# A change to a kernel

A Trainium2 kernel in Tile. Each change is traced through the code before it is run; then its result is given, and at the end why.

## The inputs

From the reference program:

~~~python
D_MODEL = 2048
BATCH = 1
SEQ = 128
DEPTH = 1
DEC_BATCH = 1
DEC_SEQ = 256
PAST_LEN = 128
GRID_W = 64
HEAD_DIM = 128
W_A = D_MODEL // 4
W_B = D_MODEL // 4
W_C = D_MODEL // 4
W_D = D_MODEL // 4
N_HEADS_A = W_A // HEAD_DIM
N_HEADS_B = W_B // HEAD_DIM
N_GROUPS_D = 4
GROUP_D = W_D // N_GROUPS_D
POOL_WINDOWS = (2, 4, 8, 16)
CHUNK_A = 64
CHUNK_B = 128
CONV_W = 3
D_FF = 5632
EPS = 1e-6
SPLIT_SIZES = (W_A,) * 5 + (W_B,) * 2 + (W_C,) * 3 + (W_D,)
D_IN = sum(SPLIT_SIZES)
SPLIT_POINTS = [int(v) for v in np.cumsum(SPLIT_SIZES)[:-1]]
kernel_name = 'hymba_style_diffusion_hgrn2_sgu_conv_pool_step'
_first_inputs = setup_inputs
_narrow_inputs = setup_inputs
~~~

The reference program's inputs, by name, type and shape:

~~~text
x_prompt: float32 [1, 128, 2048]
x_sample: float32 [1, 256, 2048]
c: float32 [1, 2048]
state_hgrn: float32 [1, 1, 2, 4, 128, 128]
c_ctx: float32 [2048]
w_ada: float32 [1, 2048, 12288]
b_ada: float32 [1, 12288]
norm_mix: float32 [1, 2048]
norm_ffn: float32 [1, 2048]
w_in: float32 [1, 2048, 5632]
lb_logits: float32 [1, 2, 512]
hgrn_norm: float32 [1, 512]
sgu_norm: float32 [1, 512]
w_sgu: float32 [1, 4, 128, 128]
b_sgu: float32 [1, 4, 128]
w_conv_c: float32 [1, 3, 512]
w_pool: float32 [1, 4, 128, 128]
pool_scale: float32 [1, 512]
w_out: float32 [1, 2048, 2048]
w_up: float32 [1, 2048, 11264]
w_conv_ffn: float32 [1, 3, 11264]
w_down: float32 [1, 5632, 2048]
norm_final: float32 [2048]
~~~

## The kernel

This version passes the check below. Parts that the changes do not touch are left out, as marked.

~~~python
import numpy as np
import concourse.bass as bass
import concourse.tile as tile
from concourse import mybir
from concourse._compat import with_exitstack
F32 = mybir.dt.float32
F32R = mybir.dt.float32r
U8 = mybir.dt.uint8
AF = mybir.ActivationFunctionType
ALU = mybir.AluOpType
PSUM = bass.MemoryType.PSUM
P = 128
D = 2048
KD = D // P
T = 384
TP = 128
TS = 256
NG = 3
D_FF = 5632
GRID_W = 64
EPS = 1e-6
RANGES = ((0, TP, 0), (TP, T, 1))
WINDOWS = (2, 4, 8, 16)
LEVELS = (1, 2, 4, 8, 16, 32, 64)
PAD = 8
PW = PAD + TP + 2 * PAD + TS + PAD
OFF = (PAD, PAD + TP + 2 * PAD)
W_V, W_GBV, W_U, W_DX, W_CC, W_CH, W_CB, W_H0 = range(8)
N_WIN = 11
DUOS = ((W_V, W_GBV), (W_U, W_DX))
ROUNDS = ((0, 2), (2, 6), (6, 16))
ADA_PE = ((3, (0, 1)), (4, (0,)))
ADA_LAST = (4, (1,))
ADA_DVE = ((2, (0, 1, 2, 3)), (5, (0, 1, 2, 3)))
START = ((), ((1,), (2,)), ((3, 4), (5, 6), (7,)))
WARM = (6, 8)
START_DVE = (3,)
PE_PER_DVE = 1.0
RATE2 = 1.1
PARTS = ((0, 16), (16, 14), (30, 14))
SMALLS = (
    ("c", 32), ("norm_mix", 16), ("norm_ffn", 16), ("norm_final", 16), ("b_ada", 96),
    ("hgrn_norm", 4), ("sgu_norm", 4), ("pool_scale", 4), ("lb", 8),
    ("wcc", 12), ("wcf", 264),
)
T_DMA = 1.46
TABLES = (AF.Silu, AF.Sigmoid, AF.Gelu_apprx_tanh, AF.Exp, AF.Sqrt)
T_MM = 0.165
T_MM512 = 0.218
class Engine:
    def __init__(self, eng, pipe, key, fixed, slow, fast, quick):
        self._e, self._p, self._k = eng, pipe, key
        self._f, self._s, self._q, self._quick = fixed, slow, fast, quick
    table = None
    def __getattr__(self, name):
        f = getattr(self._e, name)
        if name == "dma_start":
            return f
        rate = self._q if name in self._quick else self._s
        def call(*args, **kw):
            out = kw["out"] if "out" in kw else args[0]
            n = 1
            for d in out.shape[1:]:
                n *= d
            cost = self._f + rate * n
            if name == "activation":
                cost += 0.09 * any(not isinstance(kw.get(x, 0.0), float) for x in ("scale", "bias"))
                func = kw.get("func", args[2])
                if func in TABLES and func != self.table:
                    self.table, cost = func, cost + 1.28
            self._p.book(self._k, cost)
            return f(*args, **kw)
        return call
class Pipe:
    def __init__(self, nc, pools, look_dma, look_split, backlog):
        self.nc = nc
        self.V = Engine(nc.vector, self, "d", 0.075, 1.04e-3, 0.52e-3, ("tensor_copy", "tensor_scalar"))
        self.S = Engine(nc.scalar, self, "a", 0.1, 0.83e-3, 0.83e-3, ())
        self.pools = pools
        self.LD, self.LS = look_dma, look_split
        self.backlog = backlog
        self.chunks = []
        self.threads = []
        self.now = 0.0
        self.clock = {"d": 0.0, "a": 0.0, "q": 12.0}
        self.end = 0.0
    def add(self, **chunk):
        self.chunks.append(chunk)
    def book(self, key, cost):
        self.clock[key] = max(self.clock[key], self.now) + cost
        self.end = max(self.end, self.clock[key])
    def dma(self, c):
        raw = self.pools["raw" if c.get("spare") is None else "spare"].tile([P, 1024], F32, tag="raw", name="raw")
        self.nc.sync.dma_start(raw, c["src"])
        c["raw"] = raw
        self.clock["q"] = max(self.clock["q"], self.now) + T_DMA
        c["there"] = self.clock["q"] + 2.0
    def split(self, c):
        if not c.get("split", True):
            return 0
        def gen():
            c["hi"] = self.pools["hi"].tile([P, 1024], F32R, tag="hi", name="whi")
            c["lo"] = self.pools["lo"].tile([P, 1024], F32R, tag="lo", name="wlo")
            self.S.copy(c["hi"], c["raw"])
            yield
            self.V.tensor_sub(c["lo"], c["raw"], c["hi"].bitcast(F32))
# ... lines 107 to 111 left out
    hold = True
    def spawn(self, gen, delay=0.0):
        self.threads.append([gen, self.clock[delay] + 0.1 if isinstance(delay, str) else self.now + delay])
    def start(self, gen):
        self.spawn(gen)
        self.step(self.threads[-1])
    def step(self, th):
        self.end = self.now
        try:
            wait = next(th[0])
        except StopIteration:
            self.threads.remove(th)
            if th[0] in self.splits:
                self.splits.remove(th[0])
            return False
        th[1] = self.clock[wait] + 0.1 if isinstance(wait, str) else max(self.end, self.now) + (wait or 0.1)
        return True
    def run_threads(self):
        for th in list(self.threads):
            own = th[0] in self.splits
            if own and self.hold:
                continue
            while th in self.threads and th[1] <= self.now and (own or max(self.clock["d"], self.clock["a"]) - self.now < self.backlog):
                self.step(th)
    def finish(self, gen=None):
        while True:
            left = [th for th in self.threads if gen is None or th[0] is gen]
            if not left:
                return
            for th in left:
                while self.step(th):
                    pass
    def run(self):
# ... lines 145 to 148 left out
        for i in range(-1, n):
            while loaded < n:
                if "early" in self.chunks[loaded]:
                    loaded += 1
                    continue
                first = self.chunks[loaded].get("spare")
                if first is not None and i < first:
                    break
                if first is None and sum(c.get("spare") is None for c in self.chunks[i + 1:loaded]) >= self.LD:
                    break
                self.dma(self.chunks[loaded])
                loaded += 1
            while nxt < loaded and ahead < self.LS + (i >= 0):
                ahead += self.split(self.chunks[nxt])
                nxt += 1
            if i < 0:
                continue
            c = self.chunks[i]
            ahead -= c.get("split", True)
            if c.get("pre"):
                c["pre"]()
            if self.now < c["there"]:
                self.now = c["there"]
                self.run_threads()
            if c.get("gen"):
                self.finish(c["gen"])
            for cost in c["mm"](c):
                self.now += cost
                self.run_threads()
            self.chunks[i] = c = {"spare": c.get("spare")}
@with_exitstack
def trunk(ctx, tc, a, o):
    nc = tc.nc
    const = ctx.enter_context(tc.tile_pool(name="const", bufs=1))
    wp = ctx.enter_context(tc.tile_pool(name="wp", bufs=1))
    sp = ctx.enter_context(tc.tile_pool(name="sp", bufs=20))
    hp = ctx.enter_context(tc.tile_pool(name="hp", bufs=1))
    tmp = ctx.enter_context(tc.tile_pool(name="tmp", bufs=2))
    psa = ctx.enter_context(tc.tile_pool(name="psa", bufs=4, space=PSUM))
    psm = ctx.enter_context(tc.tile_pool(name="psm", bufs=4, space=PSUM))
    class WPool:
        def __init__(self, bufs):
            self.bufs = bufs
        def tile(self, *args, **kw):
            return wp.tile(*args, bufs=self.bufs, **kw)
    class Spare:
        def tile(self, shape, dtype, tag, name):
            return sp.tile(shape, dtype, tag="s", name=name)
    pipe = Pipe(nc, {"spare": Spare(), "raw": WPool(5), "hi": WPool(3), "lo": WPool(3)}, 5, 2, 2.5)
    V, S, G, PE, SY = pipe.V, pipe.S, nc.gpsimd, nc.tensor, nc.sync
    def slot(name, dtype=F32, shape=(P, 4, T)):
        return sp.tile(list(shape), dtype, tag="s", name=name)
    def row_tile(name):
        return tmp.tile([P, T], F32, name=name, tag="t", bufs=3)
    def wide(name):
        return hp.tile([P, 512], F32, name=name, tag="v2", bufs=4)
    def pair(name):
        return hp.tile([P, 2, T], F32, name=name, tag="kq", bufs=6)
    def acc(name):
        return psa.tile([P, 512], F32, tag="acc", name=name)
    def misc(name):
        return psm.tile([P, 512], F32, tag="m", name=name)
    def pe(cost, out, *args, **kw):
        PE.matmul(out, *args, **kw)
        pipe.now += cost
    n_small = sum(n for _, n in SMALLS)
    x = [slot(f"x{i}") for i in range(4)]
    sm = const.tile([P, n_small], F32, name="sm")
    posr = const.tile([P, 32], F32, name="posr")
    pos = wide("pos")
    misc_c = const.tile([P, 2 * P], F32, name="misc_c")
    def load_x(i, t, q):
        q.dma_start(t, a["xT"][i * 512:(i + 1) * 512].rearrange("(k p) t -> p k t", p=P))
# ... lines 222 to 232 left out
    at, off = {}, 0
    for name, n in SMALLS:
        at[name] = sm[:, off:off + n]
# ... lines 236 to 240 left out
    eps = const.tile([P, 1], F32, name="eps")
    G.memset(eps, EPS)
    warm = const.tile([P, 1], F32, name="warm")
    mhalf = const.tile([P, 4], F32, name="mhalf")
    G.memset(mhalf, -0.5)
    masks = const.tile([P, 8, P], U8, name="masks")
    mix = {}
    sqacc = const.tile([P, T], F32, name="sqacc")
    mods = const.tile([P, 6, KD, 2], F32, name="mods")
    def late_constants():
        lower_bounds()
        for i in range(2):
            m = wide("mload")
            G.dma_start(m, a["masks"][:, 512 * i:512 * (i + 1)])
            V.tensor_copy(masks[:, 4 * i:4 * i + 4].rearrange("p l t -> p (l t)"), m)
    def mixer_weights():
        t = slot("mixw", shape=(P, 12, P))
        mix["wsT"], mix["wpl"], mix["bsg"] = t[:, 0:4], t[:, 4:8], t[:, 8:12]
        G.dma_start(mix["wsT"], a["w_sguT"].rearrange("h s p -> s h p"))
        G.dma_start(mix["wpl"], a["w_pool"].rearrange("g i o -> i g o"))
        G.dma_start(mix["bsg"], a["b_sgu"].rearrange("(o n) -> o n", o=1).to_broadcast([P, 512]).rearrange("q (h p) -> q h p", h=4))
    def mixer_state():
        mix["st0"] = slot("st0", shape=(P, 8, P))
        G.dma_start(mix["st0"], a["state"].rearrange("d h k v -> k (d h) v"))
    lb8 = at["lb"]
    lbt = const.tile([P, 4, 8], F32, name="lbt")
    lb, omlb = lbt[:, 0], lbt[:, 1]
    def lower_bounds():
        V.tensor_max(lbt[:, 0], lb8, lb8)
        V.tensor_sub(lbt[:, 1], lb8, lbt[:, 0])
        S.activation(lbt[:, 2], lbt[:, 1], AF.Exp)
        V.reciprocal(lbt[:, 3], lbt[:, 2])
        V.tensor_mul(lbt[:, 2], lbt[:, 2], lbt[:, 3])
        V.tensor_sub(lb, lbt[:, 2], lbt[:, 2])
        V.tensor_scalar(out=omlb, in0=lb, scalar1=-1.0, scalar2=1.0, op0=ALU.mult, op1=ALU.add)
    pick = const.tile([P, 64], F32, name="pick")
    G.memset(pick, 0.0)
    G.memset(pick[:, 31:32], 1.0)
    svp = const.tile([P, 64], F32, name="svp")
# ... lines 280 to 283 left out
    def mean_square_rows(ps, sq):
        for g in range(NG):
            pe(0.21, ps[:, g:g + 1], sq[:, g * P:(g + 1) * P], one1, start=True, stop=True)
    def rstd_of(ps, n, count, name):
        r = tmp.tile([P, n], F32, name=f"{name}_r")
        V.tensor_scalar(out=r, in0=ps[:, 0:n], scalar1=1.0 / count, scalar2=EPS, op0=ALU.mult, op1=ALU.add)
        q = tmp.tile([P, n], F32, name=f"{name}_q")
        G.tensor_tensor(out=q, in0=r, in1=mhalf[:, 0:n], op=ALU.pow)
        return q
    def diags(q):
        out = []
        for g in range(NG):
            dg = tmp.tile([P, P], F32, name="dg", bufs=3)
            V.tensor_scalar(out=dg, in0=ident, scalar1=q[:, g:g + 1], scalar2=None, op0=ALU.mult)
            out.append(dg)
        return out
    def broadcast_rows(dst, dgs):
        for g in range(NG):
            pe(0.22, dst[:, g * P:(g + 1) * P], ones, dgs[g], start=True, stop=True)
    bc1 = tmp.tile([P, T], F32, name="bc1", bufs=1)
    def add_pos(xt, i, pos, posr):
        lat = xt[:, :, TP:T].rearrange("p k (r c) -> p k r c", c=GRID_W)
        if i < 2:
            add = posr[:, 16 * i:16 * i + 16].rearrange("p (k c) -> p k c", c=4).unsqueeze(3).to_broadcast([P, 4, 4, GRID_W])
        else:
            add = pos[:, 256 * (i - 2):256 * (i - 1)].rearrange("p (k c) -> p k c", c=GRID_W).unsqueeze(2).to_broadcast([P, 4, 4, GRID_W])
        for k in range(4):
            V.tensor_add(lat[:, k], lat[:, k], add[:, k])
    n1 = {}
    def input_squares(i):
        add_pos(x[i], i, pos, posr)
        n1[i] = slot("sq0")
        for k in range(0, 4, 2):
            S.activation(n1[i][:, k:k + 2], x[i][:, k:k + 2], AF.Square)
    def keep_warm(n):
        ps = misc("ps_warm")
        for _ in range(n):
            PE.matmul(ps[:, 0:2 * P], ident, misc_c, start=True, stop=True)
    def input_pairs(i):
        V.tensor_add(n1[i][:, 0:2], n1[i][:, 0:2], n1[i][:, 2:4])
    def input_sums(i):
        if i == 0:
            n1["ps"] = misc("ps_n1")
        for k in range(2):
            PE.matmul(n1["ps"][:, 0:T], ones, n1[i][:, k], start=i == 0 and k == 0, stop=i == 3 and k == 1)
    def input_norm():
        v1 = row_tile("v1")
        S.activation(v1, n1["ps"][:, 0:T], AF.Sqrt, bias=eps, scale=1.0 / D)
        V.reciprocal(bc1, v1)
    def columns(ps, n, place):
        tr = tmp.tile([P, 8, 32], F32, name="tr")
        V.transpose(tr[:, 0:n].rearrange("p j c -> p (j c)"), ps[:, 0:32 * n])
        j0 = 0
        for i, k0, m in place:
            dst = mods[:, i, k0:k0 + m]
            V.tensor_add(dst, tr[:, j0:j0 + m, 0:2], b_ada[:, i, k0:k0 + m].unsqueeze(2).to_broadcast([P, m, 2]))
            if i in (1, 4):
                nm = at["norm_mix" if i == 1 else "norm_ffn"][:, k0:k0 + m]
                V.scalar_tensor_tensor(out=dst, in0=dst, scalar=1.0, in1=nm.unsqueeze(2).to_broadcast([P, m, 2]), op0=ALU.add, op1=ALU.mult)
            j0 += m
    ada_ps = {}
    def ada_pe(src, key, k0, nk, place, then=None):
        w = 256 // nk
        def mm(c):
            if k0 == 0:
                ada_ps[key] = misc("ps_ada")
            ps = ada_ps[key]
            raw = c["raw"].rearrange("p (k s n) -> p k s n", k=nk, s=4)
            for k in range(k0, k0 + nk):
                for s in range(4):
                    PE.matmul(ps[32 * s:32 * s + 32, 0:w], svp[:, 2 * k:2 * k + 32], raw[:, k - k0, s], start=k == 0, stop=k == KD - 1, tile_position=(0, 32 * s))
                yield 0.07 + w * 0.00167
            if k0 + nk == KD:
                def later():
                    columns(ada_ps.pop(key), w // 32, place)
                    yield
                    if then:
                        then()
                pipe.spawn(later(), 0.2)
        return dict(src=src, mm=mm, split=False)
    def ada_mod_pe(i, halves=(0, 1)):
        return [ada_pe(a["w_ada_pe"][i - 2, h, k], (i, h), k, 1, [(i, 8 * h, 8)]) for h in halves for k in range(KD)]
    ada_acc, pending, ada_done = {}, [], {}
    def ada_dve(src, key, k2, place, then=None):
        def mm(c):
            raw = c["raw"].rearrange("p (k n) -> p k n", k=2)
            if k2 == 0:
                while len(pending) > 1:
                    pipe.finish(pending.pop(0))
                ada_acc[key] = [wide("aacc0"), wide("aacc1")]
            t = ada_acc[key]
            for kk in range(2):
                k = 2 * k2 + kk
                for v in range(2):
                    if k == 0:
                        V.tensor_scalar(out=t[v], in0=raw[:, kk], scalar1=sv[:, k, v:v + 1], scalar2=None, op0=ALU.mult)
                    else:
                        V.scalar_tensor_tensor(out=t[v], in0=raw[:, kk], scalar=sv[:, k, v:v + 1], in1=t[v], op0=ALU.mult, op1=ALU.add)
            if k2 == 7:
                def later():
                    ps = misc("ps_mod")
                    for v in range(2):
                        for s in range(4):
                            PE.matmul(ps[32 * s:32 * s + 32, 0:P], pick[:, 31 - v:63 - v], t[v][:, s * P:(s + 1) * P], start=v == 0, stop=v == 1, tile_position=(0, 32 * s))
                    pipe.now += 0.56
                    yield 0.4
                    columns(ps, 4, place)
                    yield
                    if then:
                        then()
                pending.append(later())
                ada_done[key] = pending[-1]
                pipe.spawn(pending[-1], "d")
            yield 0.0
        return dict(src=src, mm=mm, split=False)
    def ada_mod_dve(i, q4s):
        return [ada_dve(a["w_ada_dve"][i - 2, q4, k2], (i, q4), k2, [(i, 4 * q4, 4)]) for q4 in q4s for k2 in range(8)]
    def mm_a(out, wh, wl, xh, xl, first, last):
        PE.matmul(out, wh, xh, start=first, stop=False)
        PE.matmul(out, wh, xl, start=False, stop=False)
        PE.matmul(out, wl, xh, start=False, stop=last)
    def mm_b(out, xh, xl, wh, wl, first, last):
        PE.matmul(out, xh, wh, start=first, stop=False)
        PE.matmul(out, xh, wl, start=False, stop=False)
        PE.matmul(out, xl, wh, start=False, stop=last)
    def split_affine(src, hi, lo, A, B, bc):
        t = row_tile("ht")
        V.tensor_mul(t, src, bc)
        yield
        for t0, t1, v in RANGES:
            S.activation(t[:, t0:t1], t[:, t0:t1], AF.Identity, scale=A[:, v:v + 1], bias=B[:, v:v + 1])
        S.copy(hi, t)
        yield
        V.tensor_sub(lo, t, hi.bitcast(F32))
    hh, hl = [None] * 4, [None] * 4
    def h_slots(i, name):
        hh[i] = slot(f"{name}h{i}", F32R)
        hl[i] = slot(f"{name}l{i}", F32R)
    h_done, h_queue, h_workers = set(), [], []
    def h_worker():
        while h_queue:
            yield from h_make(h_queue.pop(0))
        h_workers.pop()
    def h_make(j):
        if j % 4 == 0:
            h_slots(j // 4, "h")
        parts = split_affine(x[j // 4][:, j % 4], hh[j // 4][:, j % 4], hl[j // 4][:, j % 4], mods[:, 1, j], mods[:, 0, j], bc1)
        if j == 0:
            yield next(parts)
            pipe.hold = False
            pipe.finish(pipe.splits[0])
        yield from parts
        h_done.add(j)
    z = {}
    yh, yl = [None] * 4, [None] * 4
    def y_slots(i):
        yh[i] = slot(f"yh{i}", F32R)
        yl[i] = slot(f"yl{i}", F32R)
    def need_h(n):
        while not all(k in h_done for k in range(n)):
            for th in list(pipe.threads):
                if th in pipe.threads and th[0] not in pipe.splits:
                    pipe.step(th)
    def win_shape(grp):
        return (NG, 512) if grp in (W_V, W_GBV) else (4, T)
    def win_product(grp, out, m, k, hi, lo, first, last):
        w = slice(m * P, (m + 1) * P)
        xh, xl = hh[k // 4][:, k % 4], hl[k // 4][:, k % 4]
        if grp in (W_V, W_GBV):
            mm_b(out, xh[:, w], xl[:, w], hi, lo, first, last)
            return 3 * T_MM512
        mm_a(out[:, 0:T], hi[:, w], lo[:, w], xh, xl, first, last)
        return 3 * T_MM
    def win_duo(i, k):
        def mm(c):
            need_h(k + 1)
            for n, grp in enumerate(DUOS[i]):
                n_acc, width = win_shape(grp)
                if k == 0:
                    z[grp] = slot(f"z{grp}", shape=(P, n_acc, width))
                for m in range(n_acc):
                    t = acc("acc0")
                    s = slice(512 * n, 512 * n + 512)
                    yield win_product(grp, t, m, k, c["hi"][:, s], c["lo"][:, s], True, True)
                    (ev_add if k else ev_first)(z[grp], m, t[:, 0:width])
        return dict(src=a["w_in_1"][i, k], mm=mm)
    def win_group(grp, rnd, evac):
        k_lo, k_hi = ROUNDS[rnd]
        n_acc, width = win_shape(grp)
        accs = []
        out = []
        for k0 in range(k_lo, k_hi, 2):
            def pre(k0=k0):
                if rnd < 2 or grp == 0:
                    need_h(k0 + 2)
                if rnd == 2 and k0 == k_lo:
                    if grp == 0:
                        mixer_weights()
                    if grp == W_CC:
                        late_constants()
                    if grp == W_CB:
                        mixer_state()
            def mm(c, k0=k0):
                if k0 == k_lo:
                    accs.extend(acc(f"acc{m}") for m in range(n_acc))
                    if rnd == 0:
                        z[grp] = slot(f"z{grp}", shape=(P, n_acc, width))
                hi = c["hi"].rearrange("p (k n) -> p k n", k=2)
                lo = c["lo"].rearrange("p (k n) -> p k n", k=2)
                for m in range(n_acc):
                    for kk in range(2):
                        yield win_product(grp, accs[m], m, k0 + kk, hi[:, kk], lo[:, kk], k0 + kk == k_lo, k0 + kk == k_hi - 1)
                    if k0 + 2 == k_hi:
                        evac(z[grp], m, accs[m][:, 0:width])
            out.append(dict(src=a["w_in"][grp, k0 // 2], mm=mm, pre=pre))
        return out
    def ev_first(zt, m, t):
        S.copy(zt[:, m], t)
    def ev_add(zt, m, t):
        V.tensor_add(zt[:, m], t, zt[:, m])
    def ev_gbv(zt, m, t):
        ev_add(zt, m, t)
        if m == NG - 1:
            pipe.spawn(sgu_norm(zt), "d")
    def sgu_norm(zt):
        ms = tmp.tile([P, 4], F32, name="ms")
        for g in range(NG):
            S.activation(zt[:, g], zt[:, g], AF.Gelu_apprx_tanh)
            yield False
        for g in range(NG):
            S.activation(wide("junk"), zt[:, g], AF.Square, accum_out=ms[:, g:g + 1])
            yield False
        yield "a"
        q = rstd_of(ms, NG, 512, "sg")
        yield 0.9
        for g in range(NG):
            S.activation(zt[:, g], zt[:, g], AF.Copy, scale=q[:, g:g + 1])
            yield False
    def ev_u(zt, m, t):
        ev_add(zt, m, t)
        if m == 3:
            pipe.spawn(sgu(zt), "d")
    def sgu(u):
        for h in range(4):
            S.activation(u[:, h], u[:, h], AF.Gelu_apprx_tanh)
            yield False
        gb = z.pop(W_GBV)
        for h in range(4):
            ps = misc("ps_sgu")
            for g in range(NG):
                pe(0.22, ps[:, g * P:(g + 1) * P], gb[:, g, h * P:(h + 1) * P], mix["wsT"][:, h], start=True, stop=True)
            yield
            t = row_tile("sgt").rearrange("p (g t) -> p g t", g=NG)
            V.scalar_tensor_tensor(out=t, in0=ps[:, 0:T].rearrange("p (g t) -> p g t", g=NG), scalar=at["sgu_norm"][:, h:h + 1],
                                   in1=mix["bsg"][:, h].unsqueeze(1).to_broadcast([P, NG, P]), op0=ALU.mult, op1=ALU.add)
            V.tensor_mul(u[:, h], t.rearrange("p g t -> p (g t)"), u[:, h])
            yield
    def ev_dx(zt, m, t):
        ev_add(zt, m, t)
        if m == 3:
            pipe.spawn(pool(z.pop(W_DX)), "d")
    def pool(d):
        inv = slot("inv")
        G.dma_start(inv.rearrange("p m t -> p (m t)"), a["invcnt"].rearrange("(o n) -> o n", o=1).to_broadcast([P, 4 * T]))
        yield 3.0
        y_slots(3)
        for m in range(4):
            w = WINDOWS[m]
            pad = wide("padx")
            G.memset(pad[:, 0:PW], 0.0)
            for (t0, t1, v) in RANGES:
                S.copy(pad[:, OFF[v]:OFF[v] + t1 - t0], d[:, m, t0:t1])
            yield
            cur, nxt, step = pad, wide("pads"), 1
            while step < w:
                n = PW - 2 * step + 1
                V.tensor_add(nxt[:, 0:n], cur[:, 0:n], cur[:, step:step + n])
                cur, nxt, step = nxt, cur, 2 * step
                yield
            for (t0, t1, v) in RANGES:
                s0 = OFF[v] - w // 2
                V.tensor_mul(nxt[:, t0:t1], cur[:, s0:s0 + t1 - t0], inv[:, m, t0:t1])
            V.tensor_sub(d[:, m], nxt[:, 0:T], d[:, m])
            yield
            ps = misc("ps_pool")
            pe(0.65, ps[:, 0:T], mix["wpl"][:, m], d[:, m], start=True, stop=True)
            sc = at["pool_scale"][:, m:m + 1]
            S.activation(yh[3][:, m], ps[:, 0:T], AF.Identity, scale=sc)
            yield
            V.scalar_tensor_tensor(out=yl[3][:, m], in0=ps[:, 0:T], scalar=sc, in1=yh[3][:, m].bitcast(F32), op0=ALU.mult, op1=ALU.subtract)
            yield
    def conv3(dst, src, w, m):
        for (t0, t1, v) in RANGES:
            V.scalar_tensor_tensor(out=dst[:, t0 + 1:t1], in0=src[:, t0:t1 - 1], scalar=w[:, m, 0:1], in1=dst[:, t0 + 1:t1], op0=ALU.mult, op1=ALU.add)
            V.scalar_tensor_tensor(out=dst[:, t0:t1 - 1], in0=src[:, t0 + 1:t1], scalar=w[:, m, 2:3], in1=dst[:, t0:t1 - 1], op0=ALU.mult, op1=ALU.add)
    def ev_ch(zt, m, t):
        ev_add(zt, m, t)
        V.tensor_mul(z[W_CC][:, m], z[W_CC][:, m], zt[:, m])
        S.activation(zt[:, m], z[W_CC][:, m], AF.Copy, scale=wcc[:, m, 1:2])
        if m == 3:
            pipe.spawn(conv(z[W_CC], zt), "a")
    def conv(cc, yc):
        for m in range(4):
            conv3(yc[:, m], cc[:, m], wcc, m)
            yield
        z.pop(W_CC)
    def ev_cb(zt, m, t):
        ev_add(zt, m, t)
        if m == 3:
            def mul():
                yc = z[W_CH]
                for m in range(4):
                    V.tensor_mul(yc[:, m], yc[:, m], zt[:, m])
                    yield
                z.pop(W_CB)
            pipe.spawn(mul(), "d")
    def ev_head(zt, m, t, hd):
        ev_add(zt, m, t)
        if m == 3:
            pipe.spawn(hgrn(zt, hd), "d")
    so = o["state"]
    def hgrn(zt, hd):
        z.pop(W_H0 + hd)
        vt, st0 = z[W_V], mix["st0"]
        Q, F, B = zt[:, 0], zt[:, 1], zt[:, 2]
        for d, y in enumerate((F, B)):
            S.activation(y, y, AF.Sigmoid)
        yield False
        for d, y in enumerate((F, B)):
            c = 4 * d + hd
            S.activation(y, y, AF.Identity, scale=omlb[:, c:c + 1], bias=lb[:, c:c + 1])
        S.activation(zt[:, 3], zt[:, 3], AF.Silu)
        yield
        wk = slot("hw")
        Vf, Vb, Uf, Ub = wk[:, 0], wk[:, 1], wk[:, 2], wk[:, 3]
        kq = pair("kq")
        KM, QM = kq[:, 0], kq[:, 1]
        S.activation(Vf, F, AF.Copy, scale=-1.0, bias=1.0)
# ... lines 622 to 628 left out
        def products(km, qm):
            ps = misc("ps_sc")
            for g in range(NG):
                s = slice(g * P, (g + 1) * P)
                pe(0.22, ps[:, s], km[:, s], qm[:, s], start=True, stop=True)
            return ps
        def merge(ps, lev):
            V.copy_predicated(sc, masks[:, lev].unsqueeze(1).to_broadcast([P, NG, P]), ps[:, 0:T].rearrange("p (g t) -> p g t", g=NG))
        def halves(ap, b):
            v = ap.rearrange("p (n two b) -> p n two b", two=2, b=b)
            return v[:, :, 0], v[:, :, 1]
# ... lines 640 to 713 left out
        V.tensor_sub(yl[0][:, hd], osb, yh[0][:, hd].bitcast(F32))
    def merge_streams(main, side, rate):
        due, side = 0.0, list(side)
        for c in main:
            pipe.add(**c)
            due += rate
            while due >= 1.0 and side:
                pipe.add(**side.pop(0))
                due -= 1.0
        return side
    def rounds(rnd, evac):
        if rnd:
            return [c for g in range(N_WIN) for c in win_group(g, rnd, evac)]
        out = [c for g in range(N_WIN) if g not in sum(DUOS, ()) for c in win_group(g, rnd, evac)]
        out.insert(1, win_duo(0, 1))
        out.insert(3, win_duo(1, 1))
        return out
    def make_h(js):
        h_queue.extend(js)
        for _ in range(min(2 - len(h_workers), len(js))):
            h_workers.append(1)
            pipe.spawn(h_worker())
    def ada_first(j):
        place = [(0, j, 1), (1, j, 1)]
        return [dict(ada_pe(a["w_ada_0"][j, k4], (0, -j), 4 * k4, 4, place, lambda: make_h((j,))), spare=-1) for k4 in range(4)]
    def ada_start(j2):
        def then():
            make_h((2 * j2, 2 * j2 + 1))
        place = [(0, 2 * j2, 2), (1, 2 * j2, 2)]
        if j2 in START_DVE:
            return [ada_dve(a["w_ada_1"][j2 - 1, k2], (0, j2), k2, place, then) for k2 in range(8)]
        return [ada_pe(a["w_ada_1"][j2 - 1, k2], (0, j2), 2 * k2, 2, place, then) for k2 in range(8)]
    for rnd, (k0, k1) in enumerate(ROUNDS):
        ada = [c for j2s in START[rnd] for cs in zip(*[ada_start(j2) for j2 in j2s]) for c in cs]
        if rnd == 0:
            t0, t1, d0, d1 = ada_first(0), ada_first(1), win_duo(0, 0), win_duo(1, 0)
            for i, c in enumerate(t0 + [d0, t1[0], d1] + t1[1:]):
                c["early"] = i
            side = t0 + [d0] + t1 + [d1]
        else:
            main = rounds(rnd - 1, ev_first if rnd == 1 else ev_add)
            side = merge_streams(main, ada, len(ada) / (len(main) - 1.0))
        for c in side:
            pipe.add(**c)
    evs = {W_V: ev_add, W_GBV: ev_gbv, W_U: ev_u, W_DX: ev_dx, W_CC: ev_add, W_CH: ev_ch, W_CB: ev_cb}
    last = []
    for g in range(N_WIN):
        last += win_group(g, 2, evs.get(g) or (lambda zt, m, t, hd=g - W_H0: ev_head(zt, m, t, hd)))
    side_dve = [c for i, q4s in ADA_DVE if i == 2 for c in ada_mod_dve(i, q4s)]
    side_pe = [c for i, hs in ADA_PE for c in ada_mod_pe(i, hs)]
    mixed, due = [], 0.0
    while side_dve or side_pe:
        if side_dve:
            mixed.append(side_dve.pop(0))
        due += PE_PER_DVE
        while due >= 1.0 and side_pe:
            mixed.append(side_pe.pop(0))
            due -= 1.0
        if not side_dve:
            mixed += side_pe
            side_pe = []
    side2 = merge_streams(last, mixed, RATE2)
    x2, sq_left, FF = [None] * 4, [], {}
    def load_pos():
        P2["pos"] = wide("pos2")
        G.dma_start(P2["pos"], a["pos_c"].rearrange("p k c -> p (k c)"))
    P2 = {}
    def x_pos(i):
        add_pos(x2[i], i, P2["pos"], posr)
        yield
    def residual(t, m, gi):
        pipe.finish(ada_done[gi, m // 4])
        if gi == 2:
            pipe.finish(P2[m // 4])
        for t0, t1, v in RANGES:
            V.scalar_tensor_tensor(out=x2[m // 4][:, m % 4, t0:t1], in0=t[:, t0:t1], scalar=mods[:, gi, m, v:v + 1],
                                   in1=x2[m // 4][:, m % 4, t0:t1], op0=ALU.mult, op1=ALU.add)
    def squares(m):
        def gen():
            xt = x2[m // 4][:, m % 4]
            if m == 0:
                S.activation(sqacc, xt, AF.Square)
                return
            sq = row_tile("sq")
            S.activation(sq, xt, AF.Square)
            yield
            V.tensor_add(sqacc, sqacc, sq)
            sq_left.pop()
        if m:
            sq_left.append(m)
        pipe.spawn(gen(), "d")
    def split_y(i, src):
        y_slots(i)
        for m in range(4):
            S.copy(yh[i][:, m], src[:, m])
            yield
            V.tensor_sub(yl[i][:, m], src[:, m], yh[i][:, m].bitcast(F32))
    def wout_group(q4, ks, first, last):
        accs = []
        out = []
        for n, k0 in enumerate(ks):
            def pre(n=n):
                if first and q4 == 0:
                    if n == 0:
                        for i, src in ((2, W_CH), (1, W_U)):
                            P2["y", i] = split_y(i, z.pop(src))
                            pipe.spawn(P2["y", i])
                        load_pos()
                    if n in (2, 4):
                        pipe.finish(P2["y", 3 - n // 2])
                if first and n == 2:
                    x2[q4] = slot(f"xr{q4}")
                    load_x(q4, x2[q4], G)
                    P2[q4] = x_pos(q4)
                    pipe.spawn(P2[q4], 6.0)
                if last and q4 == 0 and n == 0:
                    pipe.finish()
                    z.pop(W_V)
            def mm(c, n=n, k0=k0):
                if n == 0:
                    accs.extend(acc(f"acc{m}") for m in range(4))
                hi = c["hi"].rearrange("p (k n) -> p k n", k=2)
                lo = c["lo"].rearrange("p (k n) -> p k n", k=2)
                for m in range(4):
                    w = slice(m * P, (m + 1) * P)
                    for kk in range(2):
                        k = k0 + kk
                        mm_a(accs[m][:, 0:T], hi[:, kk, w], lo[:, kk, w], yh[k // 4][:, k % 4], yl[k // 4][:, k % 4],
                             n == 0 and kk == 0, n == len(ks) - 1 and kk == 1)
                        yield 3 * T_MM
                    if n == len(ks) - 1:
                        residual(accs[m], 4 * q4 + m, 2)
                        if last:
                            squares(4 * q4 + m)
            out.append(dict(src=a["w_out"][q4, k0 // 2], mm=mm, pre=pre))
        return out
    main = [c for q4 in range(4) for c in wout_group(q4, (12, 14, 8, 10, 4, 6), True, False)]
    side2 = merge_streams(main, side2, len(side2) / 22.0)
    for c in side2:
        pipe.add(**c)
    room = len(pipe.chunks)
    for q4 in range(4):
        for c in wout_group(q4, (0, 2), False, True):
            pipe.add(**c)
    last_mm = pipe.chunks[-1]["mm"]
    def then_norm(c):
        yield from last_mm(c)
        FF["norm"] = norm_h2()
        pipe.spawn(FF["norm"])
    pipe.chunks[-1]["mm"] = then_norm
    for c in ada_mod_pe(*ADA_LAST):
        pipe.add(**dict(c, spare=room))
    gh, gl = {}, {}
    def norm_rows():
        while sq_left:
            yield 0.3
        ps = misc("ps_n2")
# ... lines 871 to 881 left out
    def norm_h2():
        h_done.clear()
        yield from norm_rows()
        bc_ps, bc = FF["bc"]
        def rest(k0):
            for k in range(k0, KD, 2):
                if hh2[k // 4] is None:
                    h_slots(k // 4, "h2")
                    hh2[k // 4] = True
                yield from split_affine(x2[k // 4][:, k % 4], hh[k // 4][:, k % 4], hl[k // 4][:, k % 4], mods[:, 4, k], mods[:, 3, k], bc_ps[:, 0:T] if k < 2 else bc)
                h_done.add(k)
        hh2 = [None] * 4
        for k0 in range(2):
            pipe.spawn(rest(k0))
    def g_slots(n):
        for i in range((n + 3) // 4):
            gh[i] = slot(f"gh{i}", F32R)
            gl[i] = slot(f"gl{i}", F32R)
    def up_group(part, i):
        b0, kb = PARTS[part][0] + 2 * i, 2 * i
        accs = []
        out = []
        for k2 in range(8):
            def pre(k2=k2):
                if k2 == 0 and i == 0:
                    if part == 0:
                        pipe.finish(FF["norm"])
                    g_slots(PARTS[part][1])
                if part == 0 and i == 0:
                    need_h(min(2 * k2 + 4, KD))
            def mm(c, k2=k2):
                if k2 == 0:
                    accs.extend([acc("acc0"), None, acc("acc2"), None])
                    accs[1], accs[3] = acc("acc1"), misc("acc3")
                hi = c["hi"].rearrange("p (k n) -> p k n", k=2)
                lo = c["lo"].rearrange("p (k n) -> p k n", k=2)
                for m in (0, 2, 1, 3):
                    w = slice(m * P, (m + 1) * P)
                    for kk in range(2):
                        k = 2 * k2 + kk
                        mm_a(accs[m][:, 0:T], hi[:, kk, w], lo[:, kk, w], hh[k // 4][:, k % 4], hl[k // 4][:, k % 4], k == 0, k == KD - 1)
                        yield 3 * T_MM
                    if k2 == 7 and m >= 2:
                        pipe.start(glu(accs[m - 2][:, 0:T], accs[m][:, 0:T], b0 + m - 2, kb + m - 2))
            out.append(dict(src=a["w_up"][b0 // 2, k2], mm=mm, pre=pre))
        return out
    def glu(av, ag, blk, kb):
# ... lines 929 to 945 left out
        yield
    def down_group(part, q4):
        b0, n = PARTS[part]
        accs = []
        out = []
        for k2 in range(n // 2):
            def pre(k2=k2):
                if q4 == 0 and k2 == n // 2 - 1:
                    pipe.finish()
            def mm(c, k2=k2):
                if k2 == 0:
                    accs.extend(acc(f"acc{m}") for m in range(4))
                hi = c["hi"].rearrange("p (k n) -> p k n", k=2)
                lo = c["lo"].rearrange("p (k n) -> p k n", k=2)
                for m in range(4):
                    w = slice(m * P, (m + 1) * P)
                    for kk in range(2):
                        k = 2 * k2 + kk
                        mm_a(accs[m][:, 0:T], hi[:, kk, w], lo[:, kk, w], gh[k // 4][:, k % 4], gl[k // 4][:, k % 4], k == 0, k == n - 1)
                        yield 3 * T_MM
                    if k2 == n // 2 - 1:
                        residual(accs[m], 4 * q4 + m, 5)
                        if part == len(PARTS) - 1:
                            squares(4 * q4 + m)
            out.append(dict(src=a["w_down"][q4, b0 // 2 + k2], mm=mm, pre=pre))
        return out
    g2 = [c for i, q4s in ADA_DVE if i == 5 for c in ada_mod_dve(i, q4s)]
    for part, (b0, n) in enumerate(PARTS):
        ups = [c for i in range(n // 2) for c in up_group(part, i)]
        if part == 0:
            for c in ups[:8]:
                pipe.add(**c)
            ups = ups[8:]
        g2 = merge_streams(ups, g2, 0.6)
        for q4 in range(4):
            for c in down_group(part, q4):
                pipe.add(**c)
    keep_warm(WARM[0])
    for i in range(4):
# ... lines 985 to 990 left out
    input_norm()
    pipe.chunks[4]["pre"] = lambda: (keep_warm(WARM[1]), need_h(1))
    pipe.run()
    pipe.finish()
    for _ in norm_rows():
        pass
    bc_ps, bc = FF["bc"]
    for m in range(KD):
        xt = x2[m // 4][:, m % 4]
        V.scalar_tensor_tensor(out=xt, in0=xt, scalar=at["norm_final"][:, m:m + 1], in1=bc_ps[:, 0:T] if m == 0 else bc, op0=ALU.mult, op1=ALU.mult)
        if m % 2 == 1:
            SY.dma_start(o["yT"][(m - 1) * P:(m + 1) * P].rearrange("(k p) t -> p k t", p=P), x2[m // 4][:, m % 4 - 1:m % 4 + 1])
# ... lines 1003 to 1011 left out
    masks = np.zeros((P, 8, P), f32)
# ... lines 1013 to 1025 left out
    def tiles(v):
        return np.ascontiguousarray(v.reshape(8, P, -1).transpose(1, 0, 2))
    return {"pos_r": tiles(pr), "pos_c": tiles(pc), "masks": masks.reshape(P, 8 * P), "invcnt": inv.reshape(-1), "misc": mi}
def _chunks(w, nk, cols):
    k = w.shape[0] // P
    out = []
    for cs in cols:
        g = np.concatenate([w[:, c0:c1] for c0, c1 in cs], 1)
        out.append(g.reshape(k // nk, nk, P, -1).transpose(0, 2, 1, 3).reshape(k // nk, P, -1))
    return np.stack(out)
def _weights(i):
    def cut(n, width, base=0):
        return [[(base + c, base + c + width)] for c in range(0, n, width)]
    def strips(nk, cols, tiles):
        c = _chunks(wa, nk, cols)
        return c.reshape(*c.shape[:3], nk, tiles, 4, 32).swapaxes(4, 5).reshape(c.shape)
# ... lines 1042 to 1058 left out
    def col(v):
        v = np.asarray(v).reshape(-1)
        return v.reshape(-1, P).T
    xT = np.concatenate([np.asarray(i["x_prompt"])[0], np.asarray(i["x_sample"])[0]], 0).T
    cc = np.stack([np.asarray(i["c_ctx"]), np.asarray(i["c"])[0]], -1)
    parts = {
        "c": cc.reshape(KD, P, 2).transpose(1, 0, 2).reshape(P, 32),
        "norm_mix": col(i["norm_mix"]), "norm_ffn": col(i["norm_ffn"]), "norm_final": col(i["norm_final"]),
        "b_ada": col(i["b_ada"]), "hgrn_norm": col(i["hgrn_norm"]), "sgu_norm": col(i["sgu_norm"]),
        "pool_scale": col(i["pool_scale"]), "lb": col(i["lb_logits"]),
        "wcc": np.asarray(i["w_conv_c"])[0].reshape(3, 4, P).transpose(2, 1, 0).reshape(P, 12),
# ... lines 1070 to 1082 left out
def kernel(**inputs):
# ... lines 1084 to 1087 left out
    ins = {n: nc.dram_tensor(f"in_{n}", v.shape, mybir.dt.from_np(v.dtype), kind="ExternalInput").ap() for n, v in arrays.items()}
    outs = {
        "yT": nc.dram_tensor("out_yT", (D, T), F32, kind="ExternalOutput").ap(),
        "state": nc.dram_tensor("out_state", (2, 4, P, P), F32, kind="ExternalOutput").ap(),
# ... lines 1092 to 1100 left out
~~~

## The check

Each version is built for the chip and then run in the instruction-level simulator with its race detector on. The run must end, and the outputs must be finite and agree with the reference within bounds. A version can fail by a data race, a semaphore race, a deadlock, NaN or inf, wrong values, a read of memory that it has not written, or a refusal by the build. The simulator fills memory that was never written with NaN and refuses most reads of bytes that still belong to an earlier tile. Tile gives a tile its slot at its first write; tiles of one tag take their slots in the order in which the code first writes them, while other ready work may be reordered; a deadlock over slots is found when the kernel is built.

## Change 1, to the kernel above

~~~diff
--- before.py
+++ after.py
@@ -28,15 +28,15 @@
 W_V, W_GBV, W_U, W_DX, W_CC, W_CH, W_CB, W_H0 = range(8)
 N_WIN = 11
 DUOS = ((W_V, W_GBV), (W_U, W_DX))
+ORDER = (W_V, W_GBV, W_U, W_H0, W_H0 + 1, W_H0 + 2, W_H0 + 3, W_DX, W_CC, W_CH, W_CB)
+LOADS = {W_V: "sgu", W_GBV: "masks", W_U: "state"}
 ROUNDS = ((0, 2), (2, 6), (6, 16))
-ADA_PE = ((3, (0, 1)), (4, (0,)))
+SIDES = ((True, 2, (0, 1, 2, 3), 1.0, 0.6), (False, 3, (0, 1), 1.0, 0.6), (False, 4, (0,), 55.0, 0.6))
 ADA_LAST = (4, (1,))
-ADA_DVE = ((2, (0, 1, 2, 3)), (5, (0, 1, 2, 3)))
+ROOM = 79
 START = ((), ((1,), (2,)), ((3, 4), (5, 6), (7,)))
 WARM = (6, 8)
 START_DVE = (3,)
-PE_PER_DVE = 1.0
-RATE2 = 1.1
 PARTS = ((0, 16), (16, 14), (30, 14))
 SMALLS = (
     ("c", 32), ("norm_mix", 16), ("norm_ffn", 16), ("norm_final", 16), ("b_ada", 96),
@@ -255,12 +255,13 @@
             V.tensor_copy(masks[:, 4 * i:4 * i + 4].rearrange("p l t -> p (l t)"), m)
     def mixer_weights():
         t = slot("mixw", shape=(P, 12, P))
-        mix["wsT"], mix["wpl"], mix["bsg"] = t[:, 0:4], t[:, 4:8], t[:, 8:12]
+        mix["wsT"], mix["bsg"] = t[:, 0:4], t[:, 8:12]
         G.dma_start(mix["wsT"], a["w_sguT"].rearrange("h s p -> s h p"))
-        G.dma_start(mix["wpl"], a["w_pool"].rearrange("g i o -> i g o"))
         G.dma_start(mix["bsg"], a["b_sgu"].rearrange("(o n) -> o n", o=1).to_broadcast([P, 512]).rearrange("q (h p) -> q h p", h=4))
     def mixer_state():
-        mix["st0"] = slot("st0", shape=(P, 8, P))
+        t = slot("st0", shape=(P, 12, P))
+        mix["st0"], mix["wpl"] = t[:, 0:8], t[:, 8:12]
+        G.dma_start(mix["wpl"], a["w_pool"].rearrange("g i o -> i g o"))
         G.dma_start(mix["st0"], a["state"].rearrange("d h k v -> k (d h) v"))
     lb8 = at["lb"]
     lbt = const.tile([P, 4, 8], F32, name="lbt")
@@ -370,7 +371,7 @@
             if k2 == 0:
                 while len(pending) > 1:
                     pipe.finish(pending.pop(0))
-                ada_acc[key] = [wide("aacc0"), wide("aacc1")]
+                ada_acc[key] = [(wide("aacc") if key[0] == 5 else pair("aacc").rearrange("p a t -> p (a t)"))[:, 0:512] for v in range(2)]
             t = ada_acc[key]
             for kk in range(2):
                 k = 2 * k2 + kk
@@ -435,6 +436,7 @@
         yield from parts
         h_done.add(j)
     z = {}
+    mixers = {}
     yh, yl = [None] * 4, [None] * 4
     def y_slots(i):
         yh[i] = slot(f"yh{i}", F32R)
@@ -476,13 +478,8 @@
             def pre(k0=k0):
                 if rnd < 2 or grp == 0:
                     need_h(k0 + 2)
-                if rnd == 2 and k0 == k_lo:
-                    if grp == 0:
-                        mixer_weights()
-                    if grp == W_CC:
-                        late_constants()
-                    if grp == W_CB:
-                        mixer_state()
+                if rnd == 2 and k0 == k_lo and grp in LOADS:
+                    dict(sgu=mixer_weights, masks=late_constants, state=mixer_state)[LOADS[grp]]()
             def mm(c, k0=k0):
                 if k0 == k_lo:
                     accs.extend(acc(f"acc{m}") for m in range(n_acc))
@@ -541,7 +538,8 @@
     def ev_dx(zt, m, t):
         ev_add(zt, m, t)
         if m == 3:
-            pipe.spawn(pool(z.pop(W_DX)), "d")
+            mixers["d"] = pool(z.pop(W_DX))
+            pipe.spawn(mixers["d"], "d")
     def pool(d):
         inv = slot("inv")
         G.dma_start(inv.rearrange("p m t -> p (m t)"), a["invcnt"].rearrange("(o n) -> o n", o=1).to_broadcast([P, 4 * T]))
@@ -581,7 +579,8 @@
         V.tensor_mul(z[W_CC][:, m], z[W_CC][:, m], zt[:, m])
         S.activation(zt[:, m], z[W_CC][:, m], AF.Copy, scale=wcc[:, m, 1:2])
         if m == 3:
-            pipe.spawn(conv(z[W_CC], zt), "a")
+            mixers["conv"] = conv(z[W_CC], zt)
+            pipe.spawn(mixers["conv"], "a")
     def conv(cc, yc):
         for m in range(4):
             conv3(yc[:, m], cc[:, m], wcc, m)
@@ -591,16 +590,20 @@
         ev_add(zt, m, t)
         if m == 3:
             def mul():
+                pipe.finish(mixers["conv"])
                 yc = z[W_CH]
                 for m in range(4):
                     V.tensor_mul(yc[:, m], yc[:, m], zt[:, m])
                     yield
                 z.pop(W_CB)
-            pipe.spawn(mul(), "d")
+                yield from split_y(2, z.pop(W_CH))
+            mixers["c"] = mul()
+            pipe.spawn(mixers["c"], "d")
     def ev_head(zt, m, t, hd):
         ev_add(zt, m, t)
         if m == 3:
-            pipe.spawn(hgrn(zt, hd), "d")
+            mixers[hd] = hgrn(zt, hd)
+            pipe.spawn(mixers[hd], "d")
     so = o["state"]
     def hgrn(zt, hd):
         z.pop(W_H0 + hd)
@@ -757,22 +760,8 @@
             pipe.add(**c)
     evs = {W_V: ev_add, W_GBV: ev_gbv, W_U: ev_u, W_DX: ev_dx, W_CC: ev_add, W_CH: ev_ch, W_CB: ev_cb}
     last = []
-    for g in range(N_WIN):
+    for g in ORDER:
         last += win_group(g, 2, evs.get(g) or (lambda zt, m, t, hd=g - W_H0: ev_head(zt, m, t, hd)))
-    side_dve = [c for i, q4s in ADA_DVE if i == 2 for c in ada_mod_dve(i, q4s)]
-    side_pe = [c for i, hs in ADA_PE for c in ada_mod_pe(i, hs)]
-    mixed, due = [], 0.0
-    while side_dve or side_pe:
-        if side_dve:
-            mixed.append(side_dve.pop(0))
-        due += PE_PER_DVE
-        while due >= 1.0 and side_pe:
-            mixed.append(side_pe.pop(0))
-            due -= 1.0
-        if not side_dve:
-            mixed += side_pe
-            side_pe = []
-    side2 = merge_streams(last, mixed, RATE2)
     x2, sq_left, FF = [None] * 4, [], {}
     def load_pos():
         P2["pos"] = wide("pos2")
@@ -808,27 +797,25 @@
             S.copy(yh[i][:, m], src[:, m])
             yield
             V.tensor_sub(yl[i][:, m], src[:, m], yh[i][:, m].bitcast(F32))
-    def wout_group(q4, ks, first, last):
+    def wout_group(q4, ks):
         accs = []
         out = []
         for n, k0 in enumerate(ks):
             def pre(n=n):
-                if first and q4 == 0:
+                if q4 == 0:
                     if n == 0:
-                        for i, src in ((2, W_CH), (1, W_U)):
-                            P2["y", i] = split_y(i, z.pop(src))
-                            pipe.spawn(P2["y", i])
+                        mixers["b"] = split_y(1, z.pop(W_U))
+                        pipe.spawn(mixers["b"])
                         load_pos()
-                    if n in (2, 4):
-                        pipe.finish(P2["y", 3 - n // 2])
-                if first and n == 2:
+                    for i in ((0, 1, 2, 3) if k0 == 0 else ("?bcd"[k0 // 4],)):
+                        pipe.finish(mixers[i])
+                    if k0 == 0:
+                        z.pop(W_V)
+                if n == 2:
                     x2[q4] = slot(f"xr{q4}")
                     load_x(q4, x2[q4], G)
                     P2[q4] = x_pos(q4)
                     pipe.spawn(P2[q4], 6.0)
-                if last and q4 == 0 and n == 0:
-                    pipe.finish()
-                    z.pop(W_V)
             def mm(c, n=n, k0=k0):
                 if n == 0:
                     accs.extend(acc(f"acc{m}") for m in range(4))
@@ -843,18 +830,21 @@
                         yield 3 * T_MM
                     if n == len(ks) - 1:
                         residual(accs[m], 4 * q4 + m, 2)
-                        if last:
-                            squares(4 * q4 + m)
+                        squares(4 * q4 + m)
             out.append(dict(src=a["w_out"][q4, k0 // 2], mm=mm, pre=pre))
         return out
-    main = [c for q4 in range(4) for c in wout_group(q4, (12, 14, 8, 10, 4, 6), True, False)]
-    side2 = merge_streams(main, side2, len(side2) / 22.0)
-    for c in side2:
+    main = last + [c for q4 in range(4) for c in wout_group(q4, (12, 14, 0, 2, 4, 6, 8, 10))]
+    sides = [[ada_mod_dve if dve else ada_mod_pe, i, parts, start, rate] for dve, i, parts, start, rate in SIDES]
+    sides = [[make(i, parts), start, rate] for make, i, parts, start, rate in sides]
+    for n, c in enumerate(main):
+        if n == ROOM:
+            room = len(pipe.chunks)
         pipe.add(**c)
-    room = len(pipe.chunks)
-    for q4 in range(4):
-        for c in wout_group(q4, (0, 2), False, True):
-            pipe.add(**c)
+        for side in sides:
+            while side[0] and n + 1 >= side[1]:
+                pipe.add(**side[0].pop(0))
+                side[1] += 1.0 / side[2]
+    assert not any(side[0] for side in sides)
     last_mm = pipe.chunks[-1]["mm"]
     def then_norm(c):
         yield from last_mm(c)
@@ -969,7 +959,7 @@
                             squares(4 * q4 + m)
             out.append(dict(src=a["w_down"][q4, b0 // 2 + k2], mm=mm, pre=pre))
         return out
-    g2 = [c for i, q4s in ADA_DVE if i == 5 for c in ada_mod_dve(i, q4s)]
+    g2 = ada_mod_dve(5, (0, 1, 2, 3))
     for part, (b0, n) in enumerate(PARTS):
         ups = [c for i in range(n // 2) for c in up_group(part, i)]
         if part == 0:
~~~

### Trace

1. The hunks, in the diff's order.
 - Constants: `ORDER` puts the four heads after `W_U`. `LOADS` moves masks to `W_GBV` and state to `W_U`. `SIDES` and `ROOM` replace the mixing rates.
 - `mixer_weights`/`mixer_state`: `wpl` moves from the "mixw" slot into `st0`, shape (P, 12, P), tag "s".
 - `ada_dve`: accumulators for keys other than 5 move from tag "v2" to tag "kq".
 - `mixers` holds generators. `mul` finishes the convolution and then runs `split_y(2, ...)`.
 - `wout_group`: one pass of eight k pairs per quarter instead of six and two.
 - Main list: sides interleave by chunk number, and `room` is taken at n = 79.
 - `g2` is the same 32 chunks as before.

2. Moved constants. `pool` reads `mix["wpl"]`, and `mixer_state` runs at the first round-2 chunk of `W_U`, before DX ends. `late_constants` runs at `W_GBV`, before any head reads `lb`, `omlb` or `masks`. The state loads before H0. `t[:, 4:8]` of "mixw" is now unwritten, but no printed line names it. Every moved read has an earlier writer.

3. Operands of `aacc`. `pair` gives [P, 2, 384]; rearranged it is [P, 768], cut to 512. The writers are VectorE, and the reader is `t[v][:, s * P:(s + 1) * P]`, at most column 511. All of it is SBUF F32. The bytes are written at k = 0 by `tensor_scalar`. These operands are legal.

4. Tag "kq", 6 slots. `while len(pending) > 1` leaves at most one unfinished key, so at most 4 accumulators are live beside the heads' pairs. An accumulator needs only weight data, `sv`, and PE with a misc bank, none of which waits on a head's pair. It therefore always frees its slot once it has one. The heads' peak is partly left out (`hgrn`), so no exact total can be formed.

5. Tag "s", 20 slots. In round 2 only k = 6..15 is read, so `hh[0]`/`hl[0]` are dead and 6 h slots remain. With 11 z and "mixw" that is 18; with `st0`, 19. After `sgu`, GBV and "mixw" die, giving 17. The first head adds "hw" (18), and two y slots make 20. If two heads overlap, is there a cycle at 21? The remaining win groups need no new slot: their z tiles exist, their matmuls read h, and their evacuations write z. The last win group frees 6 h slots. Other ready work may pass a waiting write, so the shortage only delays.

6. Sides. DVE group 2: 32 chunks from n + 1 = 2 at 0.6 a chunk, the last near 54. Group 3: 32 PE chunks, also by about 53. Group 4: 16 chunks from 55 at rate 55, done within a chunk or two. `main` has 55 + 32 = 87 chunks, so the assertion holds. `residual` finishes `ada_done[2, 0]` first at n = 62, and that key exists.

7. `ROOM` = 79 is the first chunk of q4 = 3. At n = 81 the loader takes n = 86, and then all 16 spare loads. Only afterwards does `pre` (n = 2 within the quarter) write `x2[3]`. Live then: three x2 and eight y, 11, so 9 are free against 16 spares and one x2. Does this lock? `x2[3]` needs 8 releases. y3 is last read at n = 80, y0 at 82, y1 at 84, y2 at 86: eight slots. Those matmuls need weights, splits and four acc banks freed by quarter 2's residual, none of them `x2[3]`. `add_pos` waits on the load, while the VectorE split subtractions for 85 and 86 are ready work that may pass it. No cycle is forced.

8. `wout_group.pre`. It is `def pre(n=n):`, while `k0` is read inside it and not bound. `mm` binds both. When `pre` runs, the loop has ended and `k0` is 10. So `if k0 == 0` is never true, and `"?bcd"[10 // 4]` is "c" on every trip. Bound per chunk, k0 = 2 would give "?", a KeyError; late binding avoids that. `mixers["c"]` exists: `ev_cb` sets it at m = 3 of the last win group, before n = 55. Finishing an ended generator returns at once.

9. Consequence: nothing forces the heads, `pool` or `split_y(1)` to be emitted before their matmuls. First trip, n = 55, k = 12, 13, reads `yh[3]`; `pool` was spawned about 15 chunks earlier, near 60 us in the model. At n = 57, k = 0, 1 reads `yh[0]`; the last head was spawned at about n = 35, 22 chunks or some 90 us earlier. At n = 59, k = 4 reads `yh[1]`, whose split was spawned at n = 55, four chunks (16 us) earlier, for four copies and four subtractions.

10. Are those gaps enough? `run_threads` steps a thread while the backlog is under 2.5 us. Per main chunk of about 4.3 us, VectorE is booked 1.14 for the split, 0.6 × 2.4 for the accumulation and 0.4 for evacuation, leaving about 1.3; PE work inside the threads also moves `now` forward. From n = 20 to 57 that gives perhaps 50 to 80 us, of which `pool`, the convolution and `ev_ch` take about 19. The heads' own cost is left out, so this stays open: head 0 or 1 still unfinished at n = 57, or head 2 or 3 at n = 58, would mean a read of unwritten y.

11. Dropped `z.pop(W_V)`. Does it hold a slot into the feed-forward part, where x2 4 + h2 8 + g 8 is 20? Lists `yh`/`yl` keep references to dead y tiles through that part in the same way, yet their slots must be reused there; release follows accesses, not Python names.

12. Order in `mul`: `pipe.finish(mixers["conv"])` precedes the multiplications, and `split_y` follows them on the same `yc`. `mixers["c"]` is finished at n = 55, so `yh[2]` is emitted before k = 8.

13. Accumulation in `wout`: n = 0, kk = 0 starts and n = 7, kk = 1 stops, 16 k tiles in one bank per m. The Trainium skill's PSUM page says that the first matmul of a group clears the bank's bits; each acc has its own bank, so groups do not disturb each other. One residual now adds the whole sum, and `squares` follows it.

14. Weighing. Slots, operands and accumulation close. The riskiest access is the matmul read of `yh[0]` at n = 57, whose intended finish is defeated by the late-bound `k0`. It is covered only by the pacing, with 22 chunks of slack after the last head. A late head would surface as an unwritten read; a slot cycle through "kq" is a smaller risk. The likelier forecast is that emission is complete in time and the version passes, with real doubt.

Verdict before the run: it passes the check (chance of passing: 60 in 100).

### Result

The version deadlocked.

~~~text
DeadlockException: Deadlock detected!
Tile yl0_4056 (needed by I-4120, InstTensorTensor from kernel.py::72) is waiting for a slot of tag 's' of pool 'sp' (bufs=20); all of that tag's slots are held by hh1_972, hh2_1441, hh3_1954, hl1_973, hl2_1442, hl3_1955, hw_3309, hw_3642, hw_3928, st0_2531, yh0_4055, z0_281, z10_946, z2_384, z3_415, z4_447, z5_563, z6_688, z8_824, z9_883.
Tile raw_4134 (needed by I-4135, InstDMACopy from kernel.py::94) is waiting for a slot of tag 'raw' (without tag= or offset=, a tile's tag is its name) of pool 'wp' (bufs=5); all of that tag's slots are held by raw_3901, raw_4001, raw_4060, raw_4122, raw_4128.
Tile acc3_4139 (needed by I-4162, InstMatmult from kernel.py::403) is waiting for a slot of tag 'acc' of pool 'psa' (bufs=4); all of that tag's slots are held by acc0_4136, acc1_4137, acc2_4138, acc3_3788.
If the tiles on a line above must be live at the same time, raise bufs= for their tag or give some of them another tag.
  line 1083, in kernel: with tile.TileContext(nc) as tc, tc.manual_schedule():
~~~

## Trying a fix

Tag "s" is full: six h tiles, nine z, st0, three hw and `yh0`; `yl0` would be the 21st. `ORDER` sets this off: heads 0 to 3 overlap while DX, CC, CH and CB still hold z tiles and h. I-4120, likely head 0's last subtraction, waits ahead of the evacuation of `acc3_3788`; matmul I-4162 waits for that bank, so h is never freed. One repair is to bound emission: at most two heads, and `pool`'s `inv` and two y tiles only with one head left. Finishing the older heads inside `hgrn` and `pool` keeps `ORDER`. The same slip sits at `ROOM`: sixteen spares precede `x2[3]`, whose slot then needs n = 86, while `add_pos` precedes the splits. `pre` must also bind `k0`, or the heads' finishes never run.

~~~diff
--- before.py
+++ after.py
@@ -34,5 +34,5 @@
 SIDES = ((True, 2, (0, 1, 2, 3), 1.0, 0.6), (False, 3, (0, 1), 1.0, 0.6), (False, 4, (0,), 55.0, 0.6))
 ADA_LAST = (4, (1,))
-ROOM = 79
+ROOM = 82
 START = ((), ((1,), (2,)), ((3, 4), (5, 6), (7,)))
 WARM = (6, 8)
@@ -542,4 +542,6 @@
             pipe.spawn(mixers["d"], "d")
     def pool(d):
+        for i in range(3):
+            pipe.finish(mixers[i])
         inv = slot("inv")
         G.dma_start(inv.rearrange("p m t -> p (m t)"), a["invcnt"].rearrange("(o n) -> o n", o=1).to_broadcast([P, 4 * T]))
@@ -607,4 +609,6 @@
     so = o["state"]
     def hgrn(zt, hd):
+        if hd > 1:
+            pipe.finish(mixers[hd - 2])
         z.pop(W_H0 + hd)
         vt, st0 = z[W_V], mix["st0"]
@@ -802,5 +806,5 @@
         out = []
         for n, k0 in enumerate(ks):
-            def pre(n=n):
+            def pre(n=n, k0=k0):
                 if q4 == 0:
                     if n == 0:
@@ -808,5 +812,5 @@
                         pipe.spawn(mixers["b"])
                         load_pos()
-                    for i in ((0, 1, 2, 3) if k0 == 0 else ("?bcd"[k0 // 4],)):
+                    for i in ((0, 1, 2, 3) if k0 < 4 else ("?bcd"[k0 // 4],)):
                         pipe.finish(mixers[i])
                     if k0 == 0:
~~~

With two heads, `yl0` is the 19th tile, and the next head's `hw` the 20th. `pool` peaks at 20 as well: six h, six z besides the heads', st0, y0, `inv`, y3, and head 3's z and hw. `x2[3]` now precedes the spares. Every y has its writer emitted before its matmul. The risks are forced finishes meeting paused work on "kq" or the misc banks, whose use in `hgrn` is partly left out, and a z tile of a head living longer than the message suggests. Passing is somewhat likelier than not. Chance of passing: 64 in 100.

The patched version passed the check.

The run confirms that the five hunks together close the deadlock; the patched version was not run on a chip. It cures the fault for the check by bounding live tiles. It gives up the overlap of three heads and of `pool` with heads 0 to 2. Neither `ROOM = 82` nor the bound `k0` was tested alone. Which heads hold "hw", and what stands behind I-4120, were guessed at left-out lines. `sgu` still has no finish before `split_y(1)`.

## Why change 1 failed

Tiles of one tag take slots in the order of their first writes. Where each engine keeps the written order, as under `tc.manual_schedule()`, a write that waits for a slot is safe only if whatever frees a slot can run without anything queued behind that write on its engine. Here the releases need the remaining round-2 matmuls; these need an `acc` bank, and `ev_add` frees it on VectorE, the engine of the waiting write. The kernel is traced under `tc.manual_schedule()`, so that engine issues its instructions in the order written.

Before the change the heads came last, so `pool`, `conv` and the CB multiplication could free z3, z4 and z6 at the cost of yh3 and yl3. `ORDER` keeps those tiles live under the heads.

The build refuses the slot wait while it orders the instructions. The finishes in `hgrn` and `pool` put the older heads' last uses ahead of the next head's and `pool`'s requests.

On a chip. The build stops while the instructions are being ordered, so no program exists and nothing reaches a chip.

The trace in hindsight. Step 5 found the place and even the number: "is there a cycle at 21?" It closed it with "Other ready work may pass a waiting write, so the shortage only delays." The check's words allow reordering, but `tc.manual_schedule()` keeps each engine in the written order, so this evacuation cannot pass.

Steps 4 and 7 lean on the same freedom: step 4 ignores that accumulator writes share VectorE with the heads, and step 7 lets split subtractions pass `add_pos`. Neither was reported as a failure; the patched version moves `ROOM` for step 7's case, and no run tested that alone. Step 6 misreads the start of group 2: `SIDES` gives 1.0, so its chunks begin at n + 1 = 1 and end near 53. It also misreads group 4: in `(False, 4, (0,), 55.0, 0.6)` the start is 55.0 and the rate 0.6, so its 16 chunks spread from n + 1 = 55 to 80 and are not done within a chunk or two. The assertion holds all the same, since `main` has 87 chunks, and neither slip bears on the deadlock. Step 14 then says that the slots close and names only "kq" as a slot risk, while the build stopped on tag "s".

Steps 8 and 9 read the unbound `k0` rightly. Its effect was not run; the patched version binds it with `def pre(n=n, k0=k0):` and keeps k0 = 2 away from "?".

To carry over. When a change reorders work so that tiles of one tag live longer, count the overlapping peak against `bufs`. If it exceeds the slots, check whether the instruction that frees a slot is itself queued behind the blocked write on the same engine, or depends on work that is.
